# A change to a kernel

A Trainium2 kernel in raw Bass. Each change is traced through the code before it is run; then its result is given, and at the end why.

## The inputs

From the reference program:

~~~python
D_MODEL = 1024
BATCH = 1
SEQ = 512
DEPTH = 1
N_META = 16
BLOCK = 128
LEAD = BLOCK
FOX_HD = 64
FOX_HEADS = D_MODEL // FOX_HD
FOX_W = FOX_HEADS * FOX_HD
RET_HEADS = 4
RET_DK = D_MODEL // (2 * RET_HEADS)
RET_DV = 2 * RET_DK
RET_QK = RET_HEADS * RET_DK
RET_V = RET_HEADS * RET_DV
D_FF = ((8 * D_MODEL // 3 + 127) // 128) * 128
IN_SIZES = (FOX_W, FOX_W, FOX_W, FOX_HEADS, RET_QK, RET_QK, RET_V, RET_V, D_MODEL, D_MODEL)
N_IN = sum(IN_SIZES)
IN_SPLITS = [int(s) for s in np.cumsum(IN_SIZES)[:-1]]
EPS = 1e-6
GN_EPS = 1e-5
ROPE_BASE = 10000.0
FORGET_BIAS_INIT = 3.0
NEG = -1e30
_first_inputs = first_inputs
_narrow_inputs = first_inputs
CHUNK = 64
EPS_2 = 1e-5
N_BRANCH = 2
GMLP_BLOCK = 128
GMLP_WIDTH = 1024
GMLP_GROUPS = 8
GMLP_GDIM = GMLP_WIDTH // GMLP_GROUPS
SSM_INNER = 2 * D_MODEL
SSM_HEAD_DIM = 64
SSM_HEADS = SSM_INNER // SSM_HEAD_DIM
SSM_GROUPS = 4
SSM_HPG = SSM_HEADS // SSM_GROUPS
SSM_STATE = 128
SSM_CONV = 4
SSM_CHUNK = CHUNK
def setup_inputs(seed=0):
    out = dict(first_inputs(seed))
    for name, value in second_inputs(seed + 1).items():
        if name != "x":
            out[name + "_2"] = value
    for name, value in third_inputs(seed + 2).items():
        if name != "x":
            out[name + "_3"] = value
    return out
def setup_inputs(seed=0):
    import zlib
    import numpy as np
    out = dict(_drawn_inputs(seed))
    spreads = {}
    factors = {}
    for name, (base, spread) in spreads.items():
        noise = np.random.default_rng([zlib.crc32(name.encode()), seed]).standard_normal(out[name].shape)
        drawn = base * np.exp(spread * noise) if base else spread * noise
        out[name] = jnp.asarray(drawn.astype(out[name].dtype))
    for name, factor in factors.items():
        out[name] = (out[name] * factor).astype(out[name].dtype)
    return out
~~~

## The kernel

This version passes the check below. Parts that the changes do not touch are left out, as marked.

~~~python
from contextlib import ExitStack
import numpy as np
import concourse.bass as bass
from concourse import mybir
F32 = mybir.dt.float32
ALU = mybir.AluOpType
ACT = mybir.ActivationFunctionType
AX = mybir.AxisListType
P = 128
T = 512
META = 16
TM = T + META
HALF = TM // 2
NT = T // P
D = 1024
KD = D // P
# ... lines 17 to 27 left out
U_SUMS = W_SUMS + 24 * P
# ... lines 29 to 32 left out
    def __init__(self, handle, start):
        self.h = handle
        self.start = start
# ... lines 36 to 39 left out
    def __init__(self, nc, ctx, count):
        self.free = [[ctx.enter_context(nc.semaphore(f"stage_signal_{i}")), 0] for i in range(count)]
    def take(self, total):
        handle, start = self.free.pop(0)
        self.free.append([handle, start + total])
        return Signal(handle, start)
class Own:
    def __init__(self, sem):
        self.sem, self.n, self.eng = Signal(sem, 0), 0, None
    def of(self, eng):
        self.eng = eng
        return self
# ... lines 52 to 55 left out
    def wait(self, n=None):
        self.eng.wait_ge(*self.sem(self.n if n is None else n))
class Product:
    def __init__(self, stream, weights, kt, slots, columns, width, ksplit=1, depth=None):
        self.stream, self.kt, self.slots, self.columns, self.width, self.ksplit = stream, kt, slots, columns, width, ksplit
# ... lines 61 to 63 left out
        self.first = stream.slots_planned
# ... lines 65 to 96 left out
    def done(self, group):
        return self.stream.used, self.first + (group + 1) * self.ksplit
class MixedProduct(Product):
    def __init__(self, stream, slots, kt):
        super().__init__(stream, slots[0][0], kt, len(slots), lambda k: [(0, 256, slots[k][1])], 256)
        self.views = [weights.rearrange("(k p) n -> p k n", p=P) for weights, _ in slots]
    def view_of(self, k):
        return self.views[k]
class WeightStream:
    def __init__(self, nc, ctx):
        self.ring = ctx.enter_context(nc.sbuf_tensor("weight_ring", [P, WEIGHT_SLOTS * SLOT], F32))
        self.full = [ctx.enter_context(nc.semaphore(f"weight_slot_full_{s}")) for s in range(WEIGHT_SLOTS)]
        self.used = ctx.enter_context(nc.semaphore("weight_slots_used"))
        self.loads = [0] * WEIGHT_SLOTS
        self.slots_planned = 0
        self.plans = []
        self.at = 0
    def run(self, eng, plan, ahead=True):
# ... lines 115 to 122 left out
class Kernel:
    def __init__(self, nc, ctx):
        self.nc, self.ctx = nc, ctx
        self.sems = Semaphores(nc, ctx, 146)
        self.own_act, self.own_dve, self.own_pool = (Own(ctx.enter_context(nc.semaphore(f"own_{name}"))) for name in ("act", "dve", "pool"))
        self.stream = WeightStream(nc, ctx)
        self.ps = ctx.enter_context(nc.psum_tensor("psum", [P, 8 * T], F32))
        self.ident, self.ones, self.head_ones, self.causal = (self.sb(ctx, name, P) for name in ("identity", "ones", "head_ones", "causal_mask"))
# ... lines 131 to 134 left out
        self.work = self.sb(ctx, "work", WORK)
        self.x_landed = [self.sems.take(16) for _ in range(KD)]
        self.gain_landed, self.tables_landed, self.constants = self.sems.take(16), self.sems.take(16 * 4), self.sems.take(1)
    def bank(self, b, width=T, rows=P, at=0):
        return self.ps[0:rows, b * T + at:b * T + at + width]
    def wide(self, b, width, rows=P):
        return self.bank(b, rows=rows) if width == T else self.ps[0:rows, b * T:(b + 2) * T].rearrange("p (h n) -> p h n", n=T)[:, :, 0:HALF]
    def sb(self, ctx, name, width, rows=P):
        return ctx.enter_context(self.nc.sbuf_tensor(name, [rows, width], F32))
def split(ap):
    return ap.rearrange("p (h n) -> p h n", n=HALF)
class TileNorm:
    def __init__(self, K, X, U, gain, eps, made, width=T, bank=6):
        self.K, self.X, self.U, self.gain, self.eps, self.made, self.width, self.first_bank = K, X, U, gain, eps, made, width, bank
        self.acc, self.first_r = self.place(SCRATCH), self.place(SCRATCH + 3 * TM)
        self.sq = [self.place(SCRATCH + TM), self.place(SCRATCH + 2 * TM)]
        self.bank_free = None
        self.take_signals()
    def take_signals(self):
        take = self.K.sems.take
        self.unscaled, self.squared, self.added, self.summed, self.rooted = take(KD), take(KD), take(KD - 1), take(1), take(1)
        self.scaled = take(KD)
# ... lines 157 to 160 left out
    def x(self, c):
        return self.X[:, c * TM:c * TM + self.width]
# ... lines 163 to 174 left out
        act.activation(self.u(c), self.x(c), ACT.Copy, scale=self.gain(c)).then_inc(self.unscaled.h, 1)
# ... lines 176 to 195 left out
        K, own = self.K, self.K.own_act.of(act)
        r = self.r() if self.width == T else split(self.r())
        act.wait_ge(*self.summed(1))
        own(act.activation(r, K.wide(self.first_bank, self.width), ACT.Ln, scale=1.0 / D, bias=K.eps[self.eps][:, :]))
        own.wait()
        act.activation(r, r, ACT.Exp, scale=-0.5).then_inc(self.rooted.h, 1)
class ScaledNorm(TileNorm):
    first_free = None
    def take_signals(self):
        take = self.K.sems.take
        self.unscaled, self.passed = take(KD), take(KD - 1)
        self.squared, self.added, self.summed, self.rooted, self.scaled = take(KD), take(KD - 3), take(1), take(1), take(KD)
# ... lines 208 to 214 left out
        act.activation(self.u(c), self.x(c), ACT.Copy, scale=self.gain(c)).then_inc(self.unscaled.h, 1)
# ... lines 216 to 229 left out
    def scale_tiles_dve(self, dve, r, done):
        for c in range(KD):
            dve.wait_ge(*(self.passed(c + 1) if c < KD - 1 else done))
            dve.tensor_tensor(self.u(c), self.u(c), r, ALU.mult).then_inc(self.scaled.h, 1)
    def prepare_dve(self, dve):
        pass
class DoubleNorm(ScaledNorm):
    def __init__(self, K, X, U, gain, eps, made, second_gain, second_eps):
        super().__init__(K, X, U, gain, eps, made)
        self.second_gain, self.second_eps = second_gain, second_eps
        self.second_acc, self.second_r = self.place(TEMPS), self.place(TEMPS + 3 * T)
        self.second_sq = [self.place(TEMPS + T), self.place(TEMPS + 2 * T)]
    def take_signals(self):
# ... lines 243 to 249 stand in the diff
        return self.second_r
    def prepare_dve(self, dve):
        K = self.K
        gains = K.column["final_norm_w_2"], K.column["norm1_g_3"]
        dve.tensor_tensor(K.gains[:, :], *(K.vectors[:, at:at + KD] for at in gains), ALU.mult).then_inc(self.gained.h, 1)
    def tile_act(self, act, c):
# ... lines 256 to 259 left out
        act.activation(self.second_square(c), self.x(c), ACT.Square, scale=self.gain(c)).then_inc(self.squared.h, 1)
        if c == 0:
            act.wait_ge(*self.gained(1))
        act.activation(self.u(c), self.x(c), ACT.Copy, scale=self.K.gains[:, c:c + 1]).then_inc(self.unscaled.h, 1)
# ... lines 264 to 283 left out
        K, own, r, second = self.K, self.K.own_act.of(act), self.first_r, self.second_r
        act.wait_ge(*self.summed(1))
        own(act.activation(r, K.bank(6), ACT.Ln, scale=1.0 / D, bias=K.eps[self.eps][:, :]))
        own.wait()
        act.activation(second, r, ACT.Exp, scale=-1.0).then_inc(self.rooted.h, 1)
        act.wait_ge(*self.rooted(1))
        act.activation(r, r, ACT.Exp, scale=-0.5).then_inc(self.rooted.h, 1)
        act.wait_ge(*self.weighed(1))
        own(act.activation(second, second, ACT.Ln, scale=1.0 / D, bias=K.eps[self.second_eps][:, :]))
        own.wait()
        act.activation(second, second, ACT.Exp, scale=-0.5).then_inc(self.rooted.h, 1)
    def scale_dve(self, dve, done):
        K, own, first, second = self.K, self.K.own_dve.of(dve), self.first_r, self.second_r
        dve.wait_ge(*self.rooted(1))
        dve.wait_ge(*self.summed(2))
        dve.tensor_tensor(second, second, K.bank(7), ALU.mult).then_inc(self.weighed.h, 1)
        dve.wait_ge(*self.rooted(3))
        own(dve.tensor_tensor(second, second, first, ALU.mult))
        own.wait()
# ... lines 303 to 309 stand in the diff
    def __init__(self, K, X, U, up, down, norm, width=T, conv=None, out=None):
        self.K, self.X, self.U, self.up, self.down, self.norm, self.width, self.conv, self.out = K, X, U, up, down, norm, width, conv, out
        self.next = self.follower = self.tables = None
        self.H = width // 2
        take, n = K.sems.take, up.groups
        self.jobs = n - 1 + down.groups
        self.passed, self.half_sums, self.weight_sums = take(KD - 1), take(4), take(n - 1 + down.slots)
        self.one, self.three, self.five, self.copied = (take(self.jobs) for _ in range(4))
        self.read_three, self.read_five, self.read_all, self.read_first = take(self.jobs), take(self.jobs), take(n - 1), take(2)
        self.opened, self.silus, self.products, self.hidden_sums = take(n if conv else 1), take(n), take(n), take(KF // 2)
        self.made = take(KD)
# ... lines 321 to 324 left out
    def work(self, at, width=None):
# ... lines 326 to 348 left out
        K = self.K
# ... lines 350 to 365 left out
    def sums_pool(self, pool, plan, k):
        K, own = self.K, self.K.own_pool.of(pool)
# ... lines 368 to 381 left out
    def hidden_sums_pool(self, pool, p):
        own = self.K.own_pool.of(pool)
        (b11, b12), (b21, b22) = ([self.hidden(2 * p + j, k) for k in range(2)] for j in range(2))
        t1, t2, t4 = (self.hidden_sum(i, p) for i in range(3))
# ... lines 386 to 406 left out
        K, norm, up = self.K, self.norm, self.up
# ... lines 408 to 410 left out
        for ct in range(2):
# ... lines 412 to 425 left out
        K, up = self.K, plan is self.up
        n, pairs = self.weights_of(plan, k)
        first, last_part = k % plan.ksplit == 0, k % plan.ksplit == plan.ksplit - 1
# ... lines 429 to 456 left out
        elif m in (2, 6):
            pe.wait_ge(*self.read_three(j))
        elif m in (5, 7):
# ... lines 460 to 546 left out
        K, norm = self.K, self.norm
# ... lines 548 to 559 left out
        t1, t2, t4 = (by(self.work(U_SUMS + i * KD // 2 * self.H, KD // 2 * self.H), self.H) for i in range(3))
# ... lines 561 to 575 left out
        own = self.K.own_dve.of(dve)
# ... lines 577 to 591 left out
        K, own = self.K, self.K.own_dve.of(dve)
        name_w, name_b, gate_first = self.conv
        taps = 3
        raw, acc = [self.work(self.c_at(g, ct), T) for ct in range(2)], [self.acc(ct) for ct in range(2)]
# ... lines 596 to 600 left out
        before = [own(dve.tensor_scalar(acc[ct], raw[ct], weight[ct][0], vector(K, name_b)(channel[ct]), ALU.mult, ALU.add))
                  for ct in range(2)]
# ... lines 603 to 617 left out
        own, at, up = self.K.own_dve.of(dve), 2 * c * TM, self.up.groups
# ... lines 619 to 634 left out
    def __init__(self, buf, width):
        self.buf, self.width, self.top = buf, width, 0
# ... lines 637 to 648 left out
    def two(self, first, second, count, stride, width, rows=slice(0, P)):
        return self.strided(first, (stride, count), (second - first, 2), (1, width), rows=rows)
def by(ap, n):
    return ap.rearrange("p (x n) -> p x n", n=n)
# ... lines 653 to 659 left out
    H = T // 2
    def __init__(self, buf, pitch, start, stride, work, sums):
        self.buf, self.pitch, self.start, self.stride, self.work, self.sums = buf, pitch, start, stride, work, sums
# ... lines 663 to 675 left out
    def first_sums(self, eng, own, p, count):
        b11, b12, b21, b22 = (self.tiles(p, count, j, part) for j in range(2) for part in range(2))
        t1, t2, t4 = (by(self.sum(i, p, count), self.H) for i in range(3))
        own(eng.tensor_tensor(t1, b12, b11, ALU.subtract))
        own.wait()
        own(eng.tensor_tensor(t2, b22, t1, ALU.subtract))
        own.wait()
        return eng.tensor_tensor(t4, b21, t2, ALU.subtract)
    def last_sum(self, eng, p, count):
        b12, b22 = self.tiles(p, count, 0, 1), self.tiles(p, count, 1, 1)
        return eng.tensor_tensor(b12, b22, b12, ALU.subtract)
class ApartHalves(Halves):
    def right(self, m, p):
        return self.sum(3, p) if m == 7 else super().right(m, p)
    def last_sum(self, eng, p, count):
        b12, b22 = self.tiles(p, count, 0, 1), self.tiles(p, count, 1, 1)
        return eng.tensor_tensor(by(self.sum(3, p, count), self.H), b22, b12, ALU.subtract)
class Sevens:
    H = T // 2
    ORDER = (1, 2, 6, 5, 7, 3, 4)
    PLACE = {1: (0, 0), 2: (1, 0), 6: (1, 1), 5: (2, 0), 7: (2, 1), 3: (3, 0), 4: (3, 1)}
    def __init__(self, K, plans, banks, sums_at, parts_at, made=None, after=None, by_token=(), made_before=0):
        self.K, self.banks, self.sums_at, self.parts_at, self.made, self.made_before = K, banks, sums_at, parts_at, made, made_before
        self.after, self.by_token = after, by_token
        self.slots = [(plan, k) for plan in plans for k in range(plan.slots // (2 if plan in by_token else 1))]
        self.jobs = [(plan, c) for plan in plans for c in range(plan.groups)]
        take, n = K.sems.take, len(self.jobs)
        self.weight_sums = take(len(self.slots))
        self.one, self.copied, self.three, self.read_three, self.five, self.read_five = (take(n) for _ in range(6))
        self.results = n - plans[-1].groups if made else n
        self.read_all = take(self.results)
        self.halfway, self.token_sums = (take(n * sum(plan.slots // 2 for plan in by_token)) if by_token else None for n in (1, 2))
    def job(self, plan, c=0):
# ... lines 709 to 717 left out
    def bank(self, x):
        return by(self.K.bank(self.banks[x]), self.H)
# ... lines 720 to 725 left out
        plan, k = self.slots[n]
        return self.K.stream.used, plan.first + (2 * k + 2 if plan in self.by_token else k + 1)
    def sums_pool(self, pool, n, before_last=lambda: None):
        K, own = self.K, self.K.own_pool.of(pool)
        plan, k = self.slots[n]
        if plan in self.by_token:
# ... lines 732 to 748 left out
        plan, k = self.slots[n]
# ... lines 750 to 755 left out
        own = self.K.own_pool.of(pool)
        plan, k = self.slots[n]
        a11, _, a21, a22, s1, s2, _, _ = self.token_parts(n)
# ... lines 759 to 765 left out
        a11, a12, a21, _, _, s2, s3, s4 = self.token_parts(n)
# ... lines 767 to 770 left out
        return sum(plan in self.by_token for plan, _ in self.slots[:n])
    def token_left(self, plan, k, n, m, p):
        places = self.sums_at[n]
# ... lines 774 to 779 left out
        plan, c = self.jobs[j]
# ... lines 781 to 805 left out
    def job_pe(self, pe, j, source, ready, by_pair=False):
        K = self.K
        plan, c = self.jobs[j]
        if plan in self.by_token:
# ... lines 810 to 840 left out
    def done(self, j):
        plan, c = self.jobs[j]
        if plan in self.by_token:
            return plan.done(c) if c % 2 else self.halfway(c // 2 + 1)
        return plan.done(c)
    def one_act(self, act, j):
        if j:
            act.wait_ge(*self.read_three(j))
        elif self.after:
            act.wait_ge(*self.after.read_three(len(self.after.jobs)))
        act.wait_ge(*self.one(j + 1))
        act.activation(self.part(0), self.half_bank(1), ACT.Copy).then_inc(self.copied.h, 1)
# ... lines 853 to 861 left out
    def three_into_dve(self, dve, j, c11):
        dve.wait_ge(*self.copied(j + 1))
        dve.wait_ge(*self.three(j + 1))
        dve.tensor_tensor(self.part(1), self.part(0), self.half_bank(6), ALU.add)
        dve.tensor_tensor(c11, self.part(0), self.half_bank(2), ALU.add).then_inc(self.read_three.h, 1)
    def five_into_dve(self, dve, j, c22):
        own = self.K.own_dve.of(dve)
        dve.wait_ge(*self.read_three(j + 1))
        dve.wait_ge(*self.five(j + 1))
        own(dve.tensor_tensor(self.two(*self.parts_at[2:]), self.twice(self.part(1)), self.bank(2), ALU.add))
        own.wait()
        dve.tensor_tensor(c22, self.part(3), self.half_bank(5), ALU.add).then_inc(self.read_five.h, 1)
    def all_into_dve(self, dve, j, others):
        dve.wait_ge(*self.read_five(j + 1))
        dve.wait_ge(*self.done(j))
        dve.tensor_tensor(others, self.two(*self.parts_at[2:]), self.bank(3), ALU.add).then_inc(self.read_all.h, 1)
# ... lines 878 to 883 left out
        own, p = self.K.own_dve.of(dve), self.parts_at
# ... lines 885 to 894 left out
        p, H = self.parts_at, self.H
# ... lines 896 to 900 left out
        own, first, H = self.K.own_dve.of(dve), tile * TM, self.H
# ... lines 902 to 919 left out
HALF_BANK = 256
# ... lines 921 to 926 left out
class FirstMixer:
    def __init__(self, K, d, tables, X, U, plans, scratch, norm):
        self.K, self.d, self.tables, self.X, self.U, self.plans, self.scratch, self.norm = K, d, tables, X, U, plans, scratch, norm
# ... lines 930 to 1029 left out
    def weights(self, sp, name):
        self.K.stream.run(sp, self.plans[name])
# ... lines 1032 to 1037 left out
    def gpsimd(self, pool):
        A, S, U = self.A, self.s, self.U
# ... lines 1040 to 1196 left out
        def ready(pe, m, p):
            if m == 1 and p == 0:
                pe.wait_ge(*S["tile_read"](KD - 2))
            if m == 5 and p == 0:
                pe.wait_ge(*S["tile_read"](KD - 1))
            if m == 6 and p == 0:
                pe.wait_ge(*S["u_ready"](1))
# ... lines 1204 to 1391 left out
    def early_side_pe(self, pe):
        K, S, U = self.K, self.s, self.U
# ... lines 1394 to 1959 left out
class SecondMixer:
# ... lines 1961 to 2057 left out
    def weights(self, sp, name):
        self.K.stream.run(sp, self.plans[name])
# ... lines 2060 to 2070 left out
    def done(self, place):
        name, c, plan = self.channel(place)
        return plan.done(c // 2) if c % 2 else self.s["first"](place // 2 + 1)
# ... lines 2074 to 2168 left out
    def job_pe(self, pe, name, c):
        j = self.first_job[name] + c
        side = {"w_proj_a": self.a_side, "w_proj_b": self.b_side, "w_out2": self.out_side}.get(name, self.u_side)
        for at, _ in enumerate(self.dense.job_pe(pe, j, side, lambda pe, m, p: self.side_ready_pe(pe, name, m, p) if c == 0 else None,
                                                by_pair=name == "w_out2" and c == 0)):
            if 2 <= j < 10 and at == 21:
                self.spatial_pe(pe, j - 2)
            if j in self.ROOTS and at == 11:
                self.group_sum_pe(pe, self.ROOTS.index(j))
            yield
# ... lines 2179 to 2670 left out
    def raw(self, i):
# ... lines 2672 to 2674 left out
    def taps_dve(self, dve, own, job):
        for i in range(2):
            channel, x = self.convolved_tile(job, i)
            raw = self.raw(i)
# ... lines 2679 to 2831 left out
RWKV_IN = 14
RWKV_TILES = 4
CHUNK = 64
CHUNKS = T // CHUNK
# ... lines 2836 to 2849 stand in the diff
        self.outs = Sevens(K, [plans["w_out3_last"]], (7, 6, 0, 1), sums_at, parts, self.made, made_before=4)
        self.out_side = ApartHalves(K.work, WORK, self.mixed, T, K.work, lambda i, p: self.rr + i * 2 * T + p * HALF_BANK)
    def places(self):
        A = self.A = Arena(self.K.work, WORK)
        self.mixed = A.put(KD * T)
        self.r, self.k, self.v = (A.put(4 * T) for _ in range(3))
# ... lines 2856 to 2894 left out
    def take_signals(self):
        K = self.K
        self.s = {name: K.sems.take(n) for name, n in dict(
            const_a=16 * 4, const_b=16 * 6, bias_landed=16 * P // LINES, lora_landed=16 * 2, scan_landed=16,
            cleared=1, k_cleared=1, mix_weights=1,
# ... lines 2900 to 2906 stand in the diff
            c_scored=4, c_biased=4, c_probs=4, c_weighted=4, c_turned=4, c_copied=4, c_weighed=4, c_cleared=1).items()}
    def take_scan_signals(self):
        K = self.K
        self.z = {name: K.sems.take(n) for name, n in dict(
# ... lines 2911 to 2915 left out
            scaled=4, shifted=4, out=4, out_even=2, halves_early=1, halves_late=1).items()}
        self.made = K.sems.take(KD)
    def early_sync(self, sp):
        A, S, d, tb = self.A, self.s, self.d, self.tables
# ... lines 2920 to 2930 left out
        sp.dma_start(A(self.starts, T), tb["starts64"]).then_inc(S["const_b"].h, 16)
        sp.dma_start(A(self.centre, P), tb["head_centre"]).then_inc(S["const_b"].h, 16)
        sp.dma_start(A(self.lora, T, half(0)), d["w2_3"][0]).then_inc(S["lora_landed"].h, 16)
        sp.dma_start(A(self.lora, T, half(1)), d["a2_3"][0]).then_inc(S["lora_landed"].h, 16)
    def sync(self, sp):
        A, S, Z, d, tb = self.A, self.s, self.z, self.d, self.tables
        self.weights(sp, "nsa_in")
        self.weights(sp, "nsa_last")
        sp.wait_ge(*S["hidden"](1))
        for p in range(0, P, LINES):
# ... lines 2941 to 2947 stand in the diff
        sp.wait_ge(*Z["mt_copied"](4))
        sp.dma_start(A(self.g2, T), d["g2_3"][0]).then_inc(Z["g2_landed"].h, 16)
# ... lines 2950 to 2955 stand in the diff
# ... lines 2956 to 2958 left out
# ... lines 2959 to 2966 stand in the diff
# ... lines 2967 to 2969 left out
# ... lines 2970 to 2975 stand in the diff
            pool.wait_ge(*S["rw_ready"](RWKV_ORDER.index(8 + t) + 1))
            pool.tensor_tensor(bonus, bonus, A(self.v + t * T, T), ALU.mult).then_inc(S["bonus_ready"].h, 1)
# ... lines 2978 to 2982 left out
    def feature_buffers(self, t):
        at = [self.A(x, T) for x in self.f]
        odd = t % 2
        return dict(sg=at[9 if odd else 0], a=at[10 if odd else 1], sq=at[11 if odd else 2], cl=at[12 if odd else 3],
                    kk=at[4], ma=at[5], k2=at[6], t1=at[7], e_pos=at[8])
    def chunks_of(self, t, which):
        return by(self.A(self.ar + which * 4 * T + t * T, T), CHUNK)
    def tensor(self, pe):
# ... lines 2991 to 3001 left out
        self.rwkv_slot_pe(pe, 1)
        self.hidden_pe(pe)
        pe.wait_ge(*S["k_scaled"](1))
        for b in range(2):
            pe.wait_ge(*S["q_ready"](b + 1))
            for t in range(NT):
# ... lines 3008 to 3032 stand in the diff
    def nsa_in_pe(self, pe):
# ... lines 3034 to 3068 left out
        for t in range(NT):
            if t > 1:
                pe.wait_ge(*S["q_squared"](t - 1))
            for kt in range(KD):
                weights = plan.slot(0)[:, kt, 0:width] if kt < KD - 1 else A(self.gw, width)
                last = pe.matmul(K.bank(t, width), U[:, kt * TM + t * P:kt * TM + (t + 1) * P], weights,
                                 start=kt == 0, stop=kt == KD - 1)
            if t == 1:
# ... lines 3077 to 3091 stand in the diff
            last = pe.matmul(K.bank(4 + n % 3), plan.slot(k)[:, kt, ct * P:(ct + 1) * P], self.U[:, kt * TM:kt * TM + T],
# ... lines 3093 to 3099 stand in the diff
        pe.wait_ge(*S["q_ready"](4))
# ... lines 3101 to 3127 left out
    def lora_pe(self, pe, t):
        K, A, S = self.K, self.A, self.s
        f = self.lora + t * P
        if t == 0:
            pe.wait_ge(*S["low_ready"](1))
            pe.wait_ge(*S["lora_landed"](16 * 2))
            pe.wait_ge(*S["k_ready"](2))
        else:
            pe.wait_ge(*S["lora_read"](t))
        pe.matmul(K.bank(0), A(f, P, half(0)), A(self.low, T, half(0)), start=True, stop=True)
        pe.matmul(K.bank(1), A(f, P, half(1)), A(self.low, T, half(1)), start=True, stop=True).then_inc(S["lora_done"].h, 1)
    def kk_sum_pe(self, pe, t):
# ... lines 3140 to 3160 stand in the diff
    def units(self):
# ... lines 3162 to 3168 left out
    def attention_pe(self, pe):
# ... lines 3170 to 3176 left out
        for s in range(n + 5):
            if s < n:
                i, _, j, g, br = units[s]
# ... lines 3180 to 3196 left out
    def weigh_four_pe(self, pe, units, four):
# ... lines 3198 to 3204 left out
        for tile in range(2):
            i, _, _, g, br = units[4 * four + tile]
# ... lines 3207 to 3232 left out
    def scalar(self, act):
# ... lines 3234 to 3236 left out
        for i in range(2):
            act.wait_ge(*S["kv_scaled"](i + 1))
            for par in range(2):
                for g in range(NSA_GROUPS):
# ... lines 3241 to 3246 stand in the diff
            act.activation(A(self.sq_q + t * T, T), K.bank(2 + t), ACT.Square).then_inc(S["q_squared"].h, 1)
        for br in range(2):
            for b in range(2):
                bank = by(K.ps[:, 2 * b * T:(2 * b + 2) * T], T) if br else by(K.bank(6 + b), 256)
                act.wait_ge(*(S["k_done"](br + 1) if b == 0 else self.plans["nsa_last"].done(0) if br else plan.done(3)))
                at = b * 4 * P + br * P
                act.activation(A.blocks(self.k_raw + at, 2, 2 * P, P), bank[:, :, 0:P], ACT.Copy)
                act.activation(A.blocks(self.sq_k + at, 2, 2 * P, P), bank[:, :, 0:P], ACT.Square)
                act.activation(A.blocks(self.vv + at, 2, 2 * P, P), bank[:, :, P:2 * P], ACT.Copy).then_inc(S["kv_copied"].h, 1)
        act.wait_ge(*S["q_means"](1))
        act.activation(A(self.ms, 32), A(self.ms, 32), ACT.Sqrt).then_inc(S["q_rooted"].h, 1)
        act.wait_ge(*S["k_means"](1))
        act.activation(A(self.ms + 32, 16), A(self.ms + 32, 16), ACT.Sqrt).then_inc(S["k_rooted"].h, 1)
# ... lines 3260 to 3269 stand in the diff
        self.rwkv_stay_act(act, 1)
        act.wait_ge(*S["hidden"](1))
        for i in range(2):
            rows = self.by_window(i)
            last = act.activation(A(self.tmp, P, rows), K.bank(3, P)[rows], ACT.Copy)
        last.then_inc(S["hidden_copied"].h, 1)
        for b in range(2):
            act.wait_ge(*S["k_cleared"](1))
            act.wait_ge(*S["k_turned"](b + 1))
            for g in range(NSA_GROUPS):
                last = act.activation(A(self.ks + (2 * g + b) * T, T, half(g)), K.bank(b)[half(g)], ACT.Copy,
# ... lines 3281 to 3284 left out
        act.activation(A(self.hid_k, 2 * CMP), K.bank(3, 2 * CMP, P, 2 * P), ACT.Gelu_apprx_tanh, bias=V("cmp_b1_3")(0)).then_inc(S["activated"].h, 1)
# ... lines 3286 to 3291 stand in the diff
        self.root_kk_act(act, 0)
        self.exps_act(act, 0)
        act.wait_ge(*S["kc_means"](1))
# ... lines 3295 to 3300 stand in the diff
        act.wait_ge(*S["kc_turned"](1))
        for g in range(NSA_GROUPS):
            act.activation(A(self.kc + g * CW, CMP, half(g)), K.ps[half(g), 2 * T + 256 + g * CMP:2 * T + 256 + (g + 1) * CMP], ACT.Copy,
                           scale=A(self.ngain, 1, half(g))).then_inc(S["kc_ready"].h, 1)
# ... lines 3305 to 3310 stand in the diff
        self.bonus_act(act, 1)
# ... lines 3312 to 3321 left out
    def rwkv_stay_act(self, act, k):
        K, A, S = self.K, self.A, self.s
# ... lines 3324 to 3330 stand in the diff
        act.wait_ge(*S["lora_done"](t + 1))
# ... lines 3332 to 3340 left out
    def square_kk_act(self, act, t):
        S, f = self.s, self.feature_buffers(t)
        act.wait_ge(*S["rw_ready"](RWKV_ORDER.index(4 + t) + 1))
        if t > 1:
            act.wait_ge(*S["kk_ready"](t - 1))
        act.activation(f["sq"], self.A(self.k + t * T, T), ACT.Square, scale=self.V("k_k_3")(t)).then_inc(S["kk_squared"].h, 1)
# ... lines 3347 to 3353 stand in the diff
        if t:
# ... lines 3355 to 3359 left out
        act.activation(f["cl"], f["cl"], ACT.Exp, scale=E_HALF).then_inc(S["exps"].h, 1)
# ... lines 3361 to 3367 stand in the diff
        n = len(units)
        for s in range(n + 3):
            if s >= 3:
# ... lines 3371 to 3373 left out
                if u > 4:
                    act.wait_ge(*S["weighed"]((u - 5) // 4 + 1))
                act.activation(A(self.pts[u % 5], (i + 1) * P), K.bank(2 + u % 2, (i + 1) * P), ACT.Copy).then_inc(S["copied"].h, 1)
# ... lines 3377 to 3403 left out
    def vector(self, dve):
# ... lines 3405 to 3463 left out
# ... lines 3464 to 3474 stand in the diff
        rows = slice(0, 2 * CMP)
# ... lines 3476 to 3478 left out
        for g in range(NSA_GROUPS):
            for rep in range(4):
                part = slice(32 * rep, 32 * rep + 32)
                dve.tensor_tensor(A(self.vbd + g * 256 + rep * HEAD, HEAD, part), K.ps[part, 2 * T + (1 + g) * HEAD:2 * T + (2 + g) * HEAD],
                                  A(self.b2v, HEAD, part), ALU.add).then_inc(S["vbd_ready"].h, 1)
# ... lines 3484 to 3530 left out
    def attention_dve(self, dve, own):
# ... lines 3532 to 3538 left out
        for s in range(n + 1):
            if s < n:
                i, _, j, g, br = units[s]
# ... lines 3542 to 3548 left out
            if s:
                u = s - 1
                i, _, j, g, br = units[u]
# ... lines 3552 to 4020 left out
    def scan_dve(self, dve):
# ... lines 4022 to 4090 left out
        for t in N:
# ... lines 4092 to 4094 left out
            dve.scalar_tensor_tensor(out=y, in0=y, scalar=V("ln_x_w_3")(t), in1=self.scale(t), op0=ALU.mult, op1=ALU.mult)\
               .then_inc(Z["scaled"].h, 1)
            dve.wait_ge(*S["bonus_ready"](t + 1))
            dve.wait_ge(*Z["scaled"](t + 1))
            dve.scalar_tensor_tensor(out=y, in0=y, scalar=V("ln_x_b_3")(t), in1=A(self.bonus + t * T, T), op0=ALU.add, op1=ALU.add)\
# ... lines 4100 to 4104 left out
        own = K.own_dve.of(dve)
# ... lines 4106 to 4111 stand in the diff
            dve.tensor_tensor(x_t, x_t, K.bank(ct), ALU.add).then_inc(self.made.h, 1)
# ... lines 4113 to 4132 left out
def plan_weights(K, d):
    S, plans = K.stream, {}
    def add(name, weights, kt, slots, columns, width=256, ksplit=1, depth=None):
        plans[name] = Product(S, weights, kt, slots, columns, width, ksplit, depth)
# ... lines 4137 to 4167 left out
# ... lines 4168 to 4174 stand in the diff
    add("ffn_down3", d["ffn_down_3"][0], KD, 3 * KD // 2, block(0), 256, 3, KF)
# ... lines 4176 to 4184 left out
def start_sync(sp, K, d, tables, X, up):
# ... lines 4186 to 4191 left out
    rest = slice(gains.stop, VECTOR_ROWS)
# ... lines 4193 to 4199 stand in the diff
        plans = plan_weights(K, d)
        X = K.sb(ctx, "residual", KD * TM)
        U = K.sb(ctx, "normalized", KD * TM)
# ... lines 4203 to 4214 left out
        mix1.rows = sums[0:FOX_HEADS, :]
        mix2 = SecondMixer(K, d, tables, X, U, plans, sums, norm)
        ffn2.next, ffn2.follower, norm.first_free = norm, mix2, ffn2.read_five(ffn2.jobs)
# ... lines 4218 to 4224 stand in the diff
        block_ = ctx.enter_context(nc.Block())
        @block_.sync
        def _(sp):
            start_sync(sp, K, d, tables, X, plans["ffn1_up"])
# ... lines 4229 to 4236 left out
        def _(pool):
# ... lines 4238 to 4249 left out
        def _(pe):
# ... lines 4251 to 4259 left out
        def _(act):
# ... lines 4261 to 4274 left out
        def _(dve):
# ... lines 4276 to 4321 left out
def kernel(**inputs):
# ... lines 4323 to 4329 left out
    columns, rows = {}, []
# ... lines 4331 to 4338 left out
    tables = {f"table_{name}": np.ascontiguousarray(a) for name, a in shape_tables().items()}
    def declare(name, a):
        return nc.dram_tensor(name, a.shape, mybir.dt.from_np(a.dtype), kind="ExternalInput").ap()
    d = {name[3:]: declare(name, a) for name, a in arrays.items()}
    tb = {name[6:]: declare(name, a) for name, a in tables.items()}
# ... lines 4344 to 4349 stand in the diff
~~~

## The check

Each version is built for the chip and then run in the instruction-level simulator with its race detector on. The run must end, and the outputs must be finite and agree with the reference within bounds. A version can fail by a data race, a semaphore race, a deadlock, NaN or inf, wrong values, a read of memory that it has not written, or a refusal by the build. The simulator fills memory that was never written with NaN and refuses most reads of bytes that still belong to an earlier tile.

## Change 1, to the kernel above

~~~diff
--- before.py
+++ after.py
@@ -243,7 +243,7 @@
         take = self.K.sems.take
         self.unscaled, self.passed = take(KD), take(KD - 1)
         self.squared, self.added, self.summed, self.rooted, self.scaled = take(KD), take(KD - 3), take(2), take(3), take(KD)
-        self.weighed, self.gained = take(1), take(1)
+        self.weighed, self.gained, self.settled = take(1), take(1), take(KD)
     def second_square(self, c):
         return self.second_sq[c % 2] if c else self.second_acc
     def r(self):
@@ -303,7 +303,8 @@
         self.scale_tiles_dve(dve, second, done)
     def settle_dve(self, dve):
         for c in range(KD):
-            dve.scalar_tensor_tensor(out=self.x(c), in0=self.x(c), scalar=self.gain(c), in1=self.first_r, op0=ALU.mult, op1=ALU.mult)
+            dve.scalar_tensor_tensor(out=self.x(c), in0=self.x(c), scalar=self.gain(c), in1=self.first_r, op0=ALU.mult, op1=ALU.mult)\
+               .then_inc(self.settled.h, 1)
 class FeedForward:
     BANK = {1: 6, 2: 0, 6: 1, 3: 2, 4: 3, 5: 4, 7: 5}
     UP_ORDER, DOWN_ORDER = (1, 2, 3, 6, 5, 7, 4), (1, 2, 6, 5, 7, 3, 4)
@@ -2836,14 +2837,22 @@
 BLOCKS = 2 * NT
 E_HALF = float(np.exp(-0.5))
 BIG = 3e38
+RWKV_SEVENS = 5
 RWKV_ORDER = (12, 13, 4, 5, 0, 1, 6, 7, 2, 3, 8, 9, 10, 11)
 class ThirdMixer:
-    def __init__(self, K, d, tables, X, U, plans, scratch, norm):
+    def __init__(self, K, d, tables, X, U, plans, scratch, store, norm):
         self.K, self.d, self.tables, self.X, self.U, self.plans, self.scratch, self.norm = K, d, tables, X, U, plans, scratch, norm
+        self.store = store
         self.V = lambda name: vector(K, name)
         self.places()
         self.take_signals()
         self.take_scan_signals()
+        v, bonus, ar = self.v, self.bonus, self.ar
+        places = [(v, v + T, v + 2 * T), (v + 3 * T, bonus + 2 * T, bonus + 3 * T)]
+        self.raws = ar + 2 * T
+        self.inputs = Sevens(K, [plans["rwkv_in"]], (4, 5, 6, 7), [places[n % 2] for n in range(RWKV_SEVENS)],
+                             [ar + 6 * T + i * HALF_BANK for i in range(4)])
+        self.u_side = ApartHalves(U, KD * TM, 0, TM, X, lambda i, p: i * 2 * T + p * HALF_BANK)
         norm.first_r = self.A(self.tmp, T)
         parts = [self.si + 4 * T + i * HALF_BANK for i in range(4)]
         sums_at = [[self.k + T + i * T for i in range(3)], [self.r + i * T for i in range(3)]]
@@ -2900,7 +2909,8 @@
             kv_laid=1, kv_scaled=2, windows=4, q_done=3, q_squared=4, q_means=1, q_rooted=1, q_scaled=4, q_turned=4, q_ready=4,
             k_done=2, kv_copied=4, k_means=1, k_rooted=1, k_scaled=1, k_turned=2, k_ready=2, gates_read=2,
             hidden=1, hidden_copied=1, hidden_turned=1, activated=2, second=1, kc_means=1, kc_rooted=1, kc_scaled=1, kc_turned=1, kc_ready=2, vbd_ready=8,
-            rw_done=14, rw_stay=14, rw_ready=14,
+            rw_done=7 - RWKV_SEVENS, rw_stay=14, rw_ready=14,
+            x_stored=16, x_back=16, u_summed=2,
             low_ready=2, lora_done=4, lora_read=4, kk_squared=4, kk_summed=4, kk_rooted=4, summed_w=4, ex_ready=4, exps=4,
             kk_ready=4, ma_ready=4, r_ready=4, features=4, t1_ready=4, bonus_summed=4, bonus_copied=4, bonus_ready=4,
             scored=64, scaled=64, probs=64, weighted=64, turned=64, copied=64, weighed=16, y_copied=4,
@@ -2941,7 +2951,10 @@
             shifted = bass.AP(self.scratch.tensor, P - 1 - p, [[2 * T - 1, LINES], [2 * T * LINES, NSA_HEADS], [1, BIAS_W]])
             sp.dma_start(by(A(self.bias, NSA_HEADS * BIAS_W, slice(p, p + LINES)), BIAS_W), shifted).then_inc(S["bias_landed"].h, 16)
         self.weights(sp, "rwkv_in")
+        self.weights(sp, "rwkv_rest")
         self.weights(sp, "w_out3")
+        sp.wait_ge(*S["rw_ready"](2 * RWKV_SEVENS))
+        sp.dma_start(self.tokens_of_x(), by(self.store, T)).then_inc(S["x_back"].h, 16)
         sp.wait_ge(*S["y_copied"](4))
         sp.dma_start(A(self.masks, 8 * HEAD), tb["chunk_masks"]).then_inc(S["scan_landed"].h, 16)
         sp.wait_ge(*Z["qt_ready"](4))
@@ -2950,6 +2963,8 @@
         self.weights(sp, "w_out3_last")
     def weights(self, sp, name):
         self.K.stream.run(sp, self.plans[name])
+    def tokens_of_x(self):
+        return by(self.X[:, 0:KD * TM], TM)[:, :, 0:T]
     def gpsimd(self, pool):
         A, S = self.A, self.s
         pool.wait_ge(*self.norm.made(KD))
@@ -2959,8 +2974,16 @@
         pool.memset(A(self.hid_v, 8 * CW), 0.0)
         pool.memset(A(self.vv + 2 * T, HEAD), 0.0)
         pool.memset(A(self.vbd, 8 * HEAD), 0.0).then_inc(S["cleared"].h, 1)
+        own, D = self.K.own_pool.of(pool), self.inputs
+        pool.wait_ge(*self.norm.scaled(KD))
+        pool.wait_ge(*S["x_stored"](16))
+        self.u_side.first_sums(pool, own, 0, KD // 2).then_inc(S["u_summed"].h, 1)
+        self.u_side.last_sum(pool, 0, KD // 2).then_inc(S["u_summed"].h, 1)
+        for n in range(3):
+            D.sums_pool(pool, n)
         pool.wait_ge(*S["hidden"](1))
         pool.memset(A(self.ks, 4 * T), 0.0).then_inc(S["k_cleared"].h, 1)
+        D.sums_pool(pool, 3)
         for t in range(RWKV_TILES):
             f = self.feature_buffers(t)
             pool.wait_ge(*S["summed_w"](t + 1))
@@ -2970,6 +2993,8 @@
             pool.wait_ge(*S["exps"](t + 1))
             pool.tensor_tensor(self.chunks_of(t, 1), by(A(self.r + t * T, T), CHUNK), by(f["e_pos"], CHUNK), ALU.mult)\
                 .then_inc(S["r_ready"].h, 1)
+            if t == 0:
+                self.inputs.sums_pool(pool, 4)
         for t in range(RWKV_TILES):
             bonus = A(self.bonus + t * T, T)
             pool.wait_ge(*S["bonus_copied"](t + 1))
@@ -3008,25 +3033,29 @@
                 last = pe.transpose(self.K.bank(b, P, P, t * P), self.A(self.k_raw + t * 2 * P + b * P, P), self.K.ident[:, :])
             last.then_inc(S["k_turned"].h, 1)
         self.turn_hidden_pe(pe)
-        self.rwkv_tile_pe(pe, 4)
+        job = self.rwkv_job_pe(pe, 2)
+        for _ in range(14):
+            next(job)
         self.lora_pe(pe, 0)
-        self.rwkv_tile_pe(pe, 5)
+        for _ in job:
+            pass
         self.second_pe(pe)
         self.kk_sum_pe(pe, 0)
         self.lora_pe(pe, 1)
         self.rwkv_slot_pe(pe, 3)
         self.kk_sum_pe(pe, 1)
         self.turn_kc_pe(pe)
+        self.lora_pe(pe, 2)
         self.bonus_pe(pe, 0)
-        self.lora_pe(pe, 2)
         self.rwkv_slot_pe(pe, 4)
         self.kk_sum_pe(pe, 2)
+        self.lora_pe(pe, 3)
         self.bonus_pe(pe, 1)
-        self.lora_pe(pe, 3)
         self.rwkv_slot_pe(pe, 5)
         self.kk_sum_pe(pe, 3)
+        self.rwkv_tile_pe(pe, 12)
         self.bonus_pe(pe, 2)
-        self.rwkv_slot_pe(pe, 6)
+        self.rwkv_tile_pe(pe, 13)
         self.bonus_pe(pe, 3)
         self.attention_pe(pe)
         self.scan_pe(pe)
@@ -3077,15 +3106,29 @@
                 last.then_inc(S["k_done"].h, 1)
         last.then_inc(K.stream.used, 1)
     def rwkv_slot_pe(self, pe, k):
-        for n in (2 * k, 2 * k + 1):
-            self.rwkv_tile_pe(pe, n)
+        if k < RWKV_SEVENS:
+            for _ in self.rwkv_job_pe(pe, k):
+                pass
+        else:
+            for n in (2 * k, 2 * k + 1):
+                self.rwkv_tile_pe(pe, n)
+    def rwkv_job_pe(self, pe, j):
+        S = self.s
+        def ready(pe, m, p):
+            if p == 0 and m == 1:
+                pe.wait_ge(*S["q_squared"](4))
+            elif p == 0 and m == 5:
+                pe.wait_ge(*S["kv_copied"](2))
+            elif p == 0 and m in (6, 7):
+                pe.wait_ge(*S["u_summed"](1 if m == 6 else 2))
+        return self.inputs.job_pe(pe, j, self.u_side, ready if j == 0 else lambda pe, m, p: None)
     def rwkv_tile_pe(self, pe, n):
-        K, S, plan = self.K, self.s, self.plans["rwkv_in"]
-        k, ct = n // 2, n % 2
+        K, S, plan = self.K, self.s, self.plans["rwkv_rest"]
+        k, ct = n // 2 - RWKV_SEVENS, n % 2
         if ct == 0:
             plan.wait_full(pe, k)
-        if n < 3:
-            pe.wait_ge(*(S["q_squared"](4) if n < 2 else S["kv_copied"](2)))
+        if n < 2 * RWKV_SEVENS + 3:
+            pe.wait_ge(*self.inputs.read_all(RWKV_SEVENS))
         else:
             pe.wait_ge(*S["rw_ready"](n - 2))
         for kt in range(KD):
@@ -3093,7 +3136,12 @@
                              start=kt == 0, stop=kt == KD - 1)
         last.then_inc(*((K.stream.used, 1) if ct else (S["rw_done"].h, 1)))
     def rwkv_done(self, n):
-        return self.plans["rwkv_in"].done(n // 2) if n % 2 else self.s["rw_done"](n // 2 + 1)
+        k = n // 2
+        if k < RWKV_SEVENS:
+            return self.inputs.read_all(k + 1)
+        return self.plans["rwkv_rest"].done(k - RWKV_SEVENS) if n % 2 else self.s["rw_done"](k - RWKV_SEVENS + 1)
+    def rwkv_raw(self, n):
+        return self.A(self.raws + n % 2 * T, T) if n < 2 * RWKV_SEVENS else self.K.bank(4 + n % 3)
     def hidden_pe(self, pe):
         K, A, S = self.K, self.A, self.s
         pe.wait_ge(*S["windows"](4))
@@ -3140,21 +3188,20 @@
         K, S = self.K, self.s
         pe.wait_ge(*S["kk_squared"](t + 1))
         if t == 0:
-            pe.wait_ge(*S["kv_copied"](2))
+            pe.wait_ge(*S["activated"](2))
+        elif t > 1:
+            pe.wait_ge(*S["bonus_copied"](t - 1))
         else:
-            pe.wait_ge(*S["kk_rooted"](t))
-        pe.matmul(K.bank(7), K.head_ones[:, :], self.feature_buffers(t)["sq"], start=True, stop=True).then_inc(S["kk_summed"].h, 1)
+            pe.wait_ge(*S["kk_rooted"](1))
+        pe.matmul(K.bank(3), K.head_ones[:, :], self.feature_buffers(t)["sq"], start=True, stop=True).then_inc(S["kk_summed"].h, 1)
     def bonus_pe(self, pe, t):
         K, S = self.K, self.s
         pe.wait_ge(*S["t1_ready"](t + 1))
-        if t == 0:
-            pe.wait_ge(*S["activated"](2))
-        elif t == 1:
-            pe.wait_ge(*S["kc_ready"](2))
-            pe.wait_ge(*S["vbd_ready"](8))
+        if t < RWKV_TILES - 1:
+            pe.wait_ge(*S["kk_rooted"](t + 2))
         else:
-            pe.wait_ge(*S["bonus_copied"](t - 1))
-        pe.matmul(K.bank(3 - t % 2), K.head_ones[:, :], self.feature_buffers(t)["t1"], start=True, stop=True)\
+            pe.wait_ge(*S["bonus_copied"](t))
+        pe.matmul(K.bank(3), K.head_ones[:, :], self.feature_buffers(t)["t1"], start=True, stop=True)\
             .then_inc(S["bonus_summed"].h, 1)
     HALVES = ((3, 0), (2, 1))
     TILES = (3, 0, 2, 1)
@@ -3241,6 +3288,8 @@
                     last = act.activation(A(self.kv2 + i * T + g * 256, 256, half(par)),
                                           A(self.kv_raw + i * T, T, half(g))[:, par:T:2], ACT.Copy)
         last.then_inc(S["kv_laid"].h, 1)
+        act.wait_ge(*self.norm.settled(KD))
+        act.dma_start(by(self.store, T), self.tokens_of_x()).then_inc(S["x_stored"].h, 16)
         for t in range(NT):
             act.wait_ge(*(S["q_done"](t + 1) if t < NT - 1 else plan.done(2)))
             act.activation(A(self.q_raw + t * T, T), K.bank(2 + t), ACT.Copy)
@@ -3260,10 +3309,12 @@
         act.activation(by(A(self.gates, NT * GATE_W), GATE_W), by(K.ps[:, 0:NT * T], T)[:, :, HALF_BANK:HALF_BANK + GATE_W],
                        ACT.Sigmoid).then_inc(S["gates_read"].h, 1)
         act.wait_ge(*S["mix_weights"](1))
+        self.inputs.one_act(act, 0)
         self.rwkv_stay_act(act, 0)
         for j in range(4):
             act.wait_ge(*S["q_turned"](j + 1))
             act.activation(A(self.q + j * T, T), K.bank(j), ACT.Copy, scale=V("q_norm_g_3")(0)).then_inc(S["q_ready"].h, 1)
+        self.inputs.one_act(act, 1)
         act.wait_ge(*S["rw_ready"](2))
         act.activation(A(self.low, T, half(0)), A(self.low, T, half(0)), ACT.Tanh).then_inc(S["low_ready"].h, 1)
         act.activation(A(self.glow, T), A(self.glow, T), ACT.Sigmoid).then_inc(S["low_ready"].h, 1)
@@ -3286,6 +3337,7 @@
         act.activation(by(A(self.hid_v, 8 * CW), CW)[:, :, 0:CMP].rearrange("p (g x) n -> p g x n", g=NSA_GROUPS),
                        by(K.bank(2, 2 * CMP, P, 2 * P), CMP).unsqueeze(2).to_broadcast([P, NSA_GROUPS, 4, CMP]),
                        ACT.Gelu_apprx_tanh, bias=V("cmp_b1_3")(1)).then_inc(S["activated"].h, 1)
+        self.inputs.one_act(act, 2)
         self.square_kk_act(act, 0)
         self.lora_act(act, 0)
         self.rwkv_stay_act(act, 2)
@@ -3295,6 +3347,7 @@
         act.activation(A(self.kms, 1, slice(0, 2 * CMP)), A(self.kms, 1, slice(0, 2 * CMP)), ACT.Sqrt).then_inc(S["kc_rooted"].h, 1)
         self.square_kk_act(act, 1)
         self.lora_act(act, 1)
+        self.inputs.one_act(act, 3)
         self.rwkv_stay_act(act, 3)
         self.root_kk_act(act, 1)
         self.exps_act(act, 1)
@@ -3305,6 +3358,7 @@
         self.bonus_act(act, 0)
         self.square_kk_act(act, 2)
         self.lora_act(act, 2)
+        self.inputs.one_act(act, 4)
         self.rwkv_stay_act(act, 4)
         self.root_kk_act(act, 2)
         self.exps_act(act, 2)
@@ -3324,7 +3378,7 @@
         for n in (2 * k, 2 * k + 1):
             tile = RWKV_ORDER[n]
             act.wait_ge(*self.rwkv_done(n))
-            act.activation(A(self.r + tile * T, T), K.bank(4 + n % 3), ACT.Copy, scale=self.V("rwkv_mix")(RWKV_IN + tile))\
+            act.activation(A(self.r + tile * T, T), self.rwkv_raw(n), ACT.Copy, scale=self.V("rwkv_mix")(RWKV_IN + tile))\
                 .then_inc(S["rw_stay"].h, 1)
     def lora_act(self, act, t):
         K, S, V, f = self.K, self.s, self.V, self.feature_buffers(t)
@@ -3347,7 +3401,7 @@
     def root_kk_act(self, act, t):
         S, f = self.s, self.feature_buffers(t)
         act.wait_ge(*S["kk_summed"](t + 1))
-        act.activation(f["sq"], self.K.bank(7), ACT.Sqrt).then_inc(S["kk_rooted"].h, 1)
+        act.activation(f["sq"], self.K.bank(3), ACT.Sqrt).then_inc(S["kk_rooted"].h, 1)
     def exps_act(self, act, t):
         S, f = self.s, self.feature_buffers(t)
         act.wait_ge(*S["summed_w"](t + 1))
@@ -3361,7 +3415,7 @@
     def bonus_act(self, act, t):
         S = self.s
         act.wait_ge(*S["bonus_summed"](t + 1))
-        act.activation(self.A(self.bonus + t * T, T), self.K.bank(3 - t % 2), ACT.Copy).then_inc(S["bonus_copied"].h, 1)
+        act.activation(self.A(self.bonus + t * T, T), self.K.bank(3), ACT.Copy).then_inc(S["bonus_copied"].h, 1)
     def attention_act(self, act):
         K, A, S = self.K, self.A, self.s
         units = self.units()
@@ -3464,11 +3518,18 @@
         self.scan_dve(dve)
     def rwkv_shift_dve(self, dve, k):
         K, A, S = self.K, self.A, self.s
+        if k < RWKV_SEVENS:
+            D, H, raw = self.inputs, HALF_BANK, self.raws
+            if k:
+                dve.wait_ge(*S["rw_ready"](2 * k))
+            D.three_into_dve(dve, k, A(raw, H))
+            D.five_into_dve(dve, k, A(raw + 3 * H, H))
+            D.all_into_dve(dve, k, by(A(raw + H, 2 * H), H))
         for n in (2 * k, 2 * k + 1):
             tile = RWKV_ORDER[n]
             dve.wait_ge(*S["rw_stay"](n + 1))
             moved = A(self.r + tile * T + 1, T - 1)
-            dve.scalar_tensor_tensor(out=moved, in0=K.bank(4 + n % 3, T - 1), scalar=self.V("rwkv_mix")(tile), in1=moved,
+            dve.scalar_tensor_tensor(out=moved, in0=self.rwkv_raw(n)[:, 0:T - 1], scalar=self.V("rwkv_mix")(tile), in1=moved,
                                      op0=ALU.mult, op1=ALU.add).then_inc(S["rw_ready"].h, 1)
     def compressed_keys_dve(self, dve, own):
         K, A, S = self.K, self.A, self.s
@@ -4106,6 +4167,7 @@
         self.out_side.first_sums(dve, own, 2, 2)
         self.out_side.last_sum(dve, 2, 2).then_inc(Z["halves_late"].h, 1)
         plan = self.plans["w_out3"]
+        dve.wait_ge(*S["x_back"](16))
         for ct in range(4):
             x_t = cols(self.X, ct * TM, T)
             dve.wait_ge(*(Z["out_even"](ct // 2 + 1) if ct % 2 == 0 else plan.done(ct // 2)))
@@ -4168,7 +4230,9 @@
     w = d["w_in_3"][0]
     add("nsa_in", w, KD, 4, lambda k: [(0, 256, (512, 0, 256, 768)[k])])
     add("nsa_last", w, KD - 1, 1, block(1024, 0, HALF_BANK + GATE_W), HALF_BANK + GATE_W)
-    add("rwkv_in", w, KD, RWKV_IN // 2, lambda k: [(P * i, P, 1304 + P * RWKV_ORDER[2 * k + i]) for i in range(2)])
+    rwkv = lambda first: lambda k: [(P * i, P, 1304 + P * RWKV_ORDER[2 * (first + k) + i]) for i in range(2)]
+    add("rwkv_in", w, KD, RWKV_SEVENS, rwkv(0))
+    add("rwkv_rest", w, KD, RWKV_IN // 2 - RWKV_SEVENS, rwkv(RWKV_SEVENS))
     add("w_out3", d["w_out_3"][0], KD, 2, block(0))
     add("w_out3_last", d["w_out_3"][0], KD, 2, block(512))
     add("ffn_up3", d["ffn_up_3"][0], KD, KF, lambda k: [(0, P, k * P + FF), (P, P, k * P)])
@@ -4193,7 +4257,7 @@
     sp.dma_start(K.vectors[:, rest], d["vectors"][:, rest]).then_inc(K.tables_landed.h, 16)
     for dst, name in ((K.ident, "ident"), (K.head_ones, "head_ones"), (K.causal, "causal")):
         sp.dma_start(dst[:, :], tables[name]).then_inc(K.tables_landed.h, 16)
-def three_blocks_kernel(nc, d, tables, columns, scratch, sums, out):
+def three_blocks_kernel(nc, d, tables, columns, scratch, sums, store, out):
     with ExitStack() as ctx:
         K = Kernel(nc, ctx)
         K.column = columns
@@ -4218,7 +4282,7 @@
         norm = mix2.next = TileNorm(K, X, U, V("ffn_norm_w_2"), 1e-5, mix2.made, bank=7)
         ffn3 = FeedForward(K, X, U, plans["ffn_up2"], plans["ffn_down2"], norm, conv=("ffn_conv_w_2", "ffn_conv_b_2", True))
         norm = DoubleNorm(K, X, U, V("final_norm_w_2"), 1e-5, ffn3.made, V("norm1_g_3"), 1e-6)
-        mix3 = ThirdMixer(K, d, tables, X, U, plans, scratch, norm)
+        mix3 = ThirdMixer(K, d, tables, X, U, plans, scratch, store, norm)
         ffn3.next, ffn3.follower, norm.bank_free, norm.first_free = norm, mix3, ffn3.copied(ffn3.jobs), ffn3.read_three(ffn3.jobs)
         norm = mix3.next = TileNorm(K, X, U, V("norm2_g_3"), 1e-6, mix3.made, bank=7)
         ffn4 = FeedForward(K, X, U, plans["ffn_up3"], plans["ffn_down3"], norm, conv=("conv_w_3", "conv_b_3", False), out=out)
@@ -4344,6 +4408,7 @@
     out = nc.dram_tensor("out", (D, T), F32, kind="ExternalOutput").ap()
     scratch = nc.dram_tensor("distance_bias_line", (NSA_HEADS, LINES, 2 * T), F32, kind="Internal").ap()
     sums = nc.dram_tensor("decay_sums", (SSM_HEADS, T), F32, kind="Internal").ap()
-    three_blocks_kernel(nc, d, tb, columns, scratch, sums, out)
+    store = nc.dram_tensor("residual_store", (P, KD * T), F32, kind="Internal").ap()
+    three_blocks_kernel(nc, d, tb, columns, scratch, sums, store, out)
     r = run_bass_kernel_spmd(nc, [{**arrays, **tables}], core_ids=[0])
     return np.ascontiguousarray(r.results[0]["out"].T)[None]
~~~

### Trace

1. Hunks in order.
 - `DoubleNorm` gains `settled` (KD), raised per tile in `settle_dve`.
 - `ThirdMixer` gains `store`, a `Sevens` named `inputs` on banks (4, 5, 6, 7), and `u_side` with its sums in X. Weight sums go to v and bonus+2T, raw results to ar+2T, parts to ar+6T.
 - Signals: `rw_done` 14 to 2, plus `x_stored`, `x_back`, `u_summed`.
 - SP streams `rwkv_rest` and loads X back.
 - Pool makes U sums and five weight sums.
 - PE runs jobs 0 to 4 by seven products and slots 5 and 6 as before; lora and bonus are reordered; kk and bonus share bank 3.
 - ACT stores X and runs `one_act` five times; its reads use `rwkv_raw`.
 - DVE combines the products and waits for `x_back`.
 - Plans are split 5 and 2, and a DRAM tensor (P, KD*T) is added.

2. X as scratch. `u_side` sums sit at i*1024 + p*256, with i and p up to 3, so the last column is 3072+768+256 = 4096, inside 8*528 = 4224. The store covers 8 groups of 512 columns; the 16 extra columns of tiles 0 to 6 are lost. Does anything later need them? This norm and the next have width T and `x(c)` reads T columns. Nothing printed reads the lost columns.

3. Order on X. DVE raises `settled` per tile; ACT waits `settled(KD)`, then issues the DMA with `x_stored` 16. Pool waits `x_stored(16)` before writing X; by the Trainium skill's DMA page only the full 16 means that all data landed. PE reads the sums after `u_summed`. SP waits `rw_ready(10)` before loading back, and DVE reaches count 10 only after `read_all(5)`, which needs all PE jobs. The DRAM read follows the DRAM write through the same chain. DVE waits `x_back(16)` before the first `x_t` add. X closes. Where DVE calls `settle_dve` is left out; its old input `first_r` is `tmp`, which ACT overwrites after `hidden`.

4. U sums. `first_sums(pool, own, 0, 4)` writes t1, t2, t4 with own waits between and raises `u_summed` on t4; `last_sum` of `ApartHalves` writes sum 3 and leaves U alone. With order 1, 2, 6, 5, 7, 3, 4, PE waits count 1 at m=6 and count 2 at m=7. Is a sum used before m=6? Products 1 and 2 form c11 together (`part(0) + half_bank(2)`), hence plain blocks. All Pool operands are in SBUF.

5. Block layout. `c11` goes to raw and `c22` to raw+3H. Part 2 holds part(1)+m5 and part 3 part(1)+m7; `others` adds m3 and m4, giving blocks 12 and 21. Tile 0's second token half is raw+H and tile 1's first half is raw+2H, which is `by(A(raw + H, 2 * H), H)`. `rwkv_raw(n)` at raws + n%2*512 matches.

6. Reuse of raws. For k > 0 DVE waits `rw_ready(2*k)`, and each increment follows `rw_stay(n + 1)`, so ACT's and DVE's reads are finished. ACT waits `read_all(k + 1)`, which follows the c11 and c22 writes through `read_three` and `read_five`. Reads are ordered.

7. Overlap with feature buffers. Pool writes ar+4T+t*T; t=2 and t=3 hit the parts at ar+6T. Pool waits `exps(3)`, and ACT issues exps 2 after `rwkv_stay_act(act, 4)`, which waited `read_all(5)`. That closes. The writer of ar+2T at t=2 is left out. Tile 8 (v) is written at n=10, after PE tile 10 waited `read_all(5)`; bonus+2T is written by `bonus_act(2)`, later still. Early users of these addresses are in left-out `places`.

8. PSUM at job 0. The q tiles used banks 2 to 5 and k/v banks 6 and 7 (`K.bank(6 + b)`). m=1 waits `q_squared(4)`, freeing 4 and 5 for products 1, 2, 6; m=5 waits `kv_copied(2)`, freeing 6 and 7 for 5, 7, 3, 4. No collision. In the rest plan n=10, 11, 12 take banks 5, 6, 4 after `read_all(5)`; n=13 takes bank 5 after `rw_ready(11)`, which is n=10 read. `rwkv_raw(13)` names bank 5 as well.

9. Bank 3. PE order is kk0, kk1, bonus0, kk2, bonus1, kk3, bonus2, bonus3. The waits are `activated(2)`, `kk_rooted(1)`, `kk_rooted(2)`, `bonus_copied(1)`, `kk_rooted(3)`, `bonus_copied(2)`, `kk_rooted(4)`, `bonus_copied(3)`. Each names the reader of the preceding product, so the bank is never written under a read. The second MLP and the turned keys are read at 2*T, bank 2. Attention's first waits are left out; its copies read bank 2 for unit 0 and bank 3 for unit 1.

10. Cycles in the middle. Could `bonus_pe(0)` wait for ACT work that lies behind `bonus_act(0)`? It needs `kk_rooted(2)`; `root_kk_act(act, 1)` precedes `bonus_act(act, 0)`, and `lora_act(1)`, `one_act(3)` and stay 3 precede that. PE has issued lora 1, slot 3 and kk1 by then. PE lora 2 needs `lora_read` from `lora_act(1)`, also earlier. kk2 needs `bonus_copied(1)` and `kk_squared(3)`, both before ACT's stay 4. PE lora 3 needs `lora_act(2)`, which lies before `one_act(4)`. bonus1 needs `kk_rooted(3)`, and `root_kk_act(act, 2)` precedes `bonus_act(act, 1)`. No cycle.

11. Pool against SP. SP waits `hidden(1)` before `weights(sp, "rwkv_in")`, while Pool runs sums 0 to 2 before its own `hidden(1)` wait. Is that a loop? Slot 1 already preceded `hidden_pe` in the passing order, so slots 0 and 1 must arrive by the stream's `ahead` loading. Slot 2's sums may stall Pool, but PE's hidden product comes after jobs 0 and 1 only, and those need sums 0 and 1. Pool then goes on. Sums 3 come before the feature loop and sums 4 after `exps(1)`, which needs ACT's stay 2, hence job 2 only. PE wants sums 4 at slot 4. No loop.

12. SP's new wait. `rw_ready(10)` stands after `w_out3` is streamed, and the five jobs do not depend on `x_back`. The remaining loads come later. It closes.

13. Semaphore totals. `rw_done` is raised at n=10 and n=12: two. `rwkv_done` gives counts 1 and 2, and `done(0)`, `done(1)` for odd n. `settled` 8, `u_summed` 2, DMA signals 16 each, and the `Sevens` signals 5 each match the visible increments. Twelve more takes rotate over 146 handles, so later signals land on other old handles. The old 14 against seven increments would have harmed a successor; it is corrected. Other totals and the exact rotation cannot be formed from the printed lines.

14. `one_act(1)` stands before ACT's `rw_ready(2)` wait. It needs `read_three(1)` from DVE shift 0, which that old wait needed too, and job 1's m=1. Nothing printed before job 1 on PE needs the tanh output; `lora_pe(0)` comes later. `one_act(2)` needs shift 1, as `square_kk_act(0)` did through `rw_ready(3)`. They close.

15. Weighing: no fault is found. The riskiest access is Pool's overwrite of X, closed by `pool.wait_ge(*S["x_stored"](16))` and, for the return, by `dve.wait_ge(*S["x_back"](16))`. What remains open is the left-out placement and the handle rotation. The forecast is a pass.

Verdict before the run: it passes the check (chance of passing: 75 in 100).

### Result

The version passed the check. It also gave the right result on a Trainium2 chip.

## Why change 1 passed

A near version failed with a data race:

~~~text
RaceCondition: Single-core race (core 0)
WRITE(work) without proper synchronization with prior op READ(work) which is DVE instruction #1852, but this WRITE is only synchronized with DVE instructions through #1851.
[cut]
~~~

From that version to this one:

~~~diff
--- before.py
+++ after.py
@@ -3521,4 +3521,6 @@
         if k < RWKV_SEVENS:
             D, H, raw = self.inputs, HALF_BANK, self.raws
+            if k:
+                dve.wait_ge(*S["rw_ready"](2 * k))
             D.three_into_dve(dve, k, A(raw, H))
             D.five_into_dve(dve, k, A(raw + 3 * H, H))
~~~

The easiest place to break is the reuse of the single pair of raw tiles at `self.raws`. Each of the five jobs writes c11, c22 and the two middle blocks there, where the preceding slot's `scalar_tensor_tensor` read `self.rwkv_raw(n)[:, 0:T - 1]`. Both the reads and the new writes are DVE instructions.

`if k: dve.wait_ge(*S["rw_ready"](2 * k))` keeps this right. `rw_ready` is raised on those same reading instructions, two per slot, so count 2k means that all reads of slots 0 to k-1 have completed.

The near version lacks only this wait. Its message reports a write of `work` against an earlier DVE read, #1852, with synchronization only through #1851. The pair is likely a raw block's write against the preceding slot's shift read; the message names the tensor `work`, but neither the columns in it nor the writer. The remaining waits in `three_into_dve`, on `copied` and `three`, cover ACT's copy and PE's products, and for jobs 1 and 2 no printed line makes those wait for both shift reads of the preceding slot.

The rule is drawn from the message and the one-line repair together: DVE program order alone did not order this write after the read. The Trainium skill's VectorE page supports the caution with a same-engine read-after-write that returns stale data, but does not measure this write-after-read. The near version on a chip: not run.

The trace in hindsight. Step 6 decided it: it quotes the `rw_ready(2*k)` wait and closes the reuse of the raw tiles. Its reason is thin, since what proves DVE's reads finished is `.then_inc(S["rw_ready"].h, 1)` on the reads themselves.

Step 13 is false in "would have harmed a successor": the earlier kernel had `rw_done=14` with seven increments and passed, so no wait there failed by it. Its twelve extra takes recount correctly: 1 + 3 + 8.

Step 11 guessed that `ahead` loading brings slots 0 and 1; steps 3, 7 and 9 left placement, the `settle_dve` call and attention's first waits open. The pass settles that no hang or race arose there in the simulator; the chip result was also right.

To carry over. When a change makes successive jobs on VectorE share one raw buffer in raw Bass, check that each overwrite stands behind a wait that shows the last reading instruction complete (here a signal raised by that instruction itself) or behind an explicit drain, even when reader and writer are on the same engine.
